# A change to a kernel

A Trainium2 kernel in raw Bass. Each change is traced through the code before it is run; then its result is given, and at the end why.

## The inputs

From the reference program:

~~~python
D_MODEL = 1024
BATCH = 1
SEQ = 256
DEPTH = 2
GRID_W = 64
CTX_LEN = 256
N_MIXERS = 3
CHUNK = 64
EPS = 1e-6
ALPHA = (2 * DEPTH) ** 0.25
BETA = (8 * DEPTH) ** -0.25
M_INNER = 2 * D_MODEL
M_HEADS = 4
M_DV = M_INNER // M_HEADS
M_DQK = M_DV // 2
M_CONV = 3
A_HEADS = 8
A_QLORA = 384
A_KVLORA = 256
A_DNOPE = 128
A_DROPE = 64
A_DV = 128
ROPE_BASE = 10000.0
Q_BLOCK = 128
G_HEADS = 4
G_DK = D_MODEL // (2 * G_HEADS)
G_DV = D_MODEL // G_HEADS
G_RANK = 16
G_TAU = 16.0
FFN_DIM = 2816
FFN_CONV = 3
HEAD_DIM = 64
MIX_WIDTH = D_MODEL
GROUP_WIDTH = MIX_WIDTH // 2
N_HEADS = GROUP_WIDTH // HEAD_DIM
CONV_WIDTH = 31
MOBA_BLOCK = 256
MOBA_TOPK = 3
MOBA_Q_CHUNK = 32
NSA_KV_HEADS = 2
NSA_KV_WIDTH = NSA_KV_HEADS * HEAD_DIM
NSA_CMP_LEN = 32
NSA_CMP_STRIDE = 16
NSA_CMP_HIDDEN = 256
NSA_SEL_BLOCK = 64
NSA_TOPN = 16
NSA_WINDOW = 512
NSA_Q_CHUNK = 64
NSA_FORCE = 1e4
SWA_KV_HEADS = 2
SWA_KV_WIDTH = SWA_KV_HEADS * HEAD_DIM
SWA_WINDOW = 128
BAND_Q_BLOCK = 128
NEG = -1e30
def setup_inputs(seed=0):
    out = dict(first_inputs(seed))
    for name, value in second_inputs(seed + 1).items():
        if name != "x":
            out[name + "_2"] = value
    return out
def setup_inputs(seed=0):
    import zlib
    import numpy as np
    out = dict(_drawn_inputs(seed))
    spreads = {}
    factors = {'ada_b': 3.886,
     'ffn_conv_b': 8.0,
     'm_conv_b': 6.587,
     'm_norm_g': 8.0,
     'a_w_dq': 8.0,
     'a_q_norm': 8.0,
     'a_w_uq': 8.0,
     'a_w_dkv': 4.09,
     'a_kv_norm': 8.0,
     'a_w_ukv': 2.922,
     'a_w_out': 3.798,
     'norm_g_2': 4.96,
     'a_conv_b_2': 5.072,
     'a_ln_g_2': 8.0,
     'a_ln_b_2': 8.0,
     'b_qnorm_g_2': 8.0,
     'b_knorm_g_2': 8.0,
     'c_qnorm_g_2': 8.0,
     'c_knorm_cmp_g_2': 112.0,
     'c_knorm_slc_g_2': 8.0,
     'c_knorm_win_g_2': 8.0,
     'c_pos_k_2': 26.042,
     'c_pos_v_2': 63.547,
     'c_k_b1_2': 8.0,
     'c_k_b2_2': 64.0,
     'c_v_b1_2': 64.0,
     'c_v_b2_2': 45.948,
     'd_qnorm_g_2': 8.0,
     'd_knorm_g_2': 8.0,
     'd_sinks_2': 85.615}
    for name, (base, spread) in spreads.items():
        noise = np.random.default_rng([zlib.crc32(name.encode()), seed]).standard_normal(out[name].shape)
        drawn = base * np.exp(spread * noise) if base else spread * noise
        out[name] = jnp.asarray(drawn.astype(out[name].dtype))
    for name, factor in factors.items():
        out[name] = (out[name] * factor).astype(out[name].dtype)
    return out
~~~

## The kernel

This version passes the check below. Parts that the changes do not touch are left out, as marked.

~~~python
from contextlib import ExitStack
import numpy as np
import concourse.bass as bass
from concourse import mybir
F32 = mybir.dt.float32
F32R = mybir.dt.float32r
ALU = mybir.AluOpType
ACT = mybir.ActivationFunctionType
AX = mybir.AxisListType
P = 128
D = 1024
KD = D // P
TC = 256
# ... lines 14 to 23 left out
RAW = 5
# ... lines 25 to 28 left out
CONST = BASE
# ... lines 30 to 33 left out
A2 = A1 + 32768
A3 = A2 + 65536
END = A3 + 32768
def constants():
# ... lines 38 to 55 left out
        for jb in range(2):
# ... lines 57 to 60 left out
    for jb in range(2):
# ... lines 62 to 64 left out
    first = np.concatenate([ident, ones], axis=1)
    gate = np.zeros((16, P), np.float32)
# ... lines 67 to 70 left out
class Line:
# ... lines 72 to 75 left out
    def do(self, f, *after, mark=True):
# ... lines 77 to 79 left out
        if self.chain and self.count:
            waits.append((self.sem, self.count))
# ... lines 82 to 93 left out
    def last(self):
        return [(self.sem, self.count)] if self.count else []
class Loads:
    def __init__(self, line, sem):
        self.line, self.sem, self.count = line, sem, 0
    def do(self, dst, src, *after):
        self.count += 16
        self.line.do(lambda e: e.dma_start(dst, src).then_inc(self.sem, 16), *after, mark=False)
# ... lines 102 to 115 left out
class Stages:
# ... lines 117 to 124 left out
    def flush(self):
        while self.chains:
            self.tick()
def program(nc, I, out, stop=None, dbg=None):
    ctx = ExitStack()
    with ctx:
        names = iter(range(10 ** 6))
        def at(offset, shape, dt=F32):
# ... lines 133 to 136 left out
            return nc.alloc_sbuf_tensor_at(f"t{next(names)}", shape, dt, offset=offset)
# ... lines 138 to 147 left out
        def T(offset, shape, dt=F32):
            key = (offset, tuple(shape), dt)
            if key not in tiles:
                tiles[key] = at(offset, shape, dt)
            return tiles[key]
        plan = []
        gate_d = nc.dram_tensor("gate_scratch", (16, P, TT), F32, kind="Internal").ap()
        def play(name, eng):
            emit(nc, I, out, gate_d, s, s_raw, pbank, raw, whi, wlo, T, plan, name, eng, stop, dbg)
        play(None, None)
        block = ctx.enter_context(nc.Block())
        @block.tensor
        def _(e):
            play("pe", e)
        @block.scalar
        def _(e):
            play("act", e)
        @block.vector
        def _(e):
            play("dve", e)
        @block.gpsimd
        def _(e):
            play("pool", e)
        @block.sync
        def _(e):
            play("sp", e)
class Stopped(Exception):
    pass
def emit(nc, I, out, gate_d, s, s_raw, pbank, raw, whi, wlo, T, plan, name, eng, stop, dbg):
# ... lines 177 to 184 left out
    def everything():
        return pe.last + act.last + dve.last + pool.last
    class Weights:
# ... lines 188 to 199 left out
        def load(self, n):
            w, k0, nk, segs, split = plan[n]
# ... lines 202 to 204 left out
            dst = raw[i][:, 0:nk * width].rearrange("p (k m) -> p k m", k=nk)
            o = 0
            for c0, c in segs:
                src = w[k0 * P:(k0 + nk) * P, c0:c0 + c].rearrange("(k p) m -> p k m", p=P)
                d = dst[:, :, o:o + c]
                sp.do(lambda e, d=d, src=src: e.dma_start(d, src).then_inc(s_raw[i], 16), free, mark=False)
# ... lines 211 to 213 left out
        def high(self, n):
            _, _, nk, segs, split = plan[n]
# ... lines 216 to 219 left out
            m = nk * sum(c for _, c in segs)
            free, self.half_free[h] = self.half_free[h], None
            t = act.do(lambda e: e.activation(whi[h][:, 0:m], raw[i][:, 0:m], ACT.Copy), self.ready[n], free)
            self.slot[n] = (h, [t])
            self.to_lower.append(n)
        def low(self):
            n = self.to_lower.pop(0)
            _, _, nk, segs, _ = plan[n]
            i, (h, tok) = n % RAW, self.slot[n]
            m = nk * sum(c for _, c in segs)
            t = dve.do(lambda e: e.tensor_tensor(wlo[h][:, 0:m], raw[i][:, 0:m], whi[h][:, 0:m].bitcast(F32), ALU.subtract), tok)
            self.raw_free[i] = [t]
            tok.append(t)
        def pump(self, n, split):
            while True:
# ... lines 235 to 237 left out
                elif split and self.parted < self.loaded and (self.parted <= n or self.halves - self.taken < AHEAD):
                    self.high(self.parted)
                    self.parted += 1
                    while len(self.to_lower) > 1:
# ... lines 242 to 244 left out
            while self.to_lower and self.to_lower[0] <= n:
                self.low()
        def get(self, spec):
            nk, width = spec[2], sum(c for _, c in spec[3])
            n = self.at
            self.at += 1
            if rehearse:
                plan.append(spec)
                hi, lo, tok = whi[0], wlo[0], []
                self.slot[n] = (0, [])
            else:
# ... lines 256 to 258 left out
                if spec[4]:
                    h, tok = self.slot[n]
                    hi, lo = whi[h], wlo[h]
                else:
                    hi, lo, tok = raw[n % RAW], raw[n % RAW], [self.ready[n]]
            if not spec[4]:
                hi = lo = raw[n % RAW]
            v = [x[:, 0:nk * width].rearrange("p (k m) -> p k m", k=nk) for x in (hi, lo)]
# ... lines 267 to 272 left out
                self.half_free[self.slot[n][0]] = [token]
            else:
                self.raw_free[n % RAW] = [token]
    W = Weights()
    banks = Turns([b for b in pbank[:7]])
    ADA = pbank[7]
    def mm(ps, lhsT, rhs, start, stop, *after, mark=False):
        return pe.do(lambda e: e.matmul(ps, lhsT, rhs, start=start, stop=stop, skip_group_check=True), *after, mark=mark)
# ... lines 281 to 287 stand in the diff
            o = ps[0:width, 0:N]
            kb = kblocks(K, 8)
            for k0, nk in kb:
                n, wh, wl, tok = W.get((w, k0, nk, tuple(segs), True))
                for k in range(nk):
                    kk = k0 + k
                    a, z = kk == 0, kk == K - 1
# ... lines 295 to 308 stand in the diff
            t = None
            for k0, nk in kblocks(K, kb):
                n, wh, wl, tok = W.get((w, k0, nk, tuple(segs), True))
                for j in range(NT):
                    o = bs[j][1][:, 0:width]
                    for k in range(nk):
                        kk = k0 + k
                        a, z = kk == 0, kk == K - 1 and extra is None
                        c = slice(j * P, j * P + P)
# ... lines 318 to 323 stand in the diff
                if extra:
                    t = extra(m, j, o)
                banks.give(bs[j][0], *evac(m, j, o, t))
            if between:
                between()
    def cols(c0, n, width=P):
        return [[(c0 + width * i, width)] for i in range(n)]
    def halves(src, hi, lo, *after):
        a = act.do(lambda e: e.activation(hi, src, ACT.Copy), *after)
        return dve.do(lambda e: e.tensor_tensor(lo, src, hi.bitcast(F32), ALU.subtract), a, *after)
    def finish(view):
        stores.do(dbg, view, everything())
        sp.do(lambda e: e.nop(), stores.all, mark=None)
        raise Stopped
# ... lines 338 to 347 left out
    SNK = T(CONST + 7488, [P, 8])
# ... lines 349 to 351 left out
    NV, NR, NT = (T(CONST + 4416 + 512 * i, [8, P]) for i in range(3))
    PRE = T(CONST + 6976, [8, 1])
    DN, DR = (T(CONST + 5952 + 512 * i, [8, P]) for i in range(2))
    try:
        PIN = T(A2 + 32768, [P, 5, P])
        XIN = T(A2, [P, 4, D])
        first = Loads(act, s["s_first"])
        xin = Loads(pool, s["s_x"])
        queue = first
        first.do(IDON[:], I["k_first"])
# ... lines 362 to 365 left out
        def rows(name, view):
# ... lines 367 to 370 left out
            while a < n:
# ... lines 372 to 381 left out
        def turn(t, *after):
            n = min(P, nrow - t * P)
            b, ps, free = banks.take()
            tr = pe.do(lambda e: e.transpose(ps[:, 0:n], PIN[0:n, t, :], ID[0:n, 0:n]), free, *after)
# ... lines 386 to 388 left out
        par = turn(0, first.all)
# ... lines 390 to 395 left out
        for n in ("m_norm_g", "ffn_conv_b", "norm_g_2", "a_conv_b_2", "a_ln_g_2", "a_ln_b_2",
                  "c_k_b1_2", "c_v_b1_2", "a_q_norm", "a_kv_norm"):
# ... lines 398 to 400 left out
        for n in ("c_pos_k_2", "c_pos_v_2"):
            rows(n, I[n].rearrange("a (r l) d -> (a r) (l d)", l=2))
        for n in ("b_qnorm_g_2", "c_qnorm_g_2", "d_qnorm_g_2", "b_knorm_g_2", "c_knorm_cmp_g_2", "c_knorm_slc_g_2",
                  "c_knorm_win_g_2", "c_k_b2_2", "d_knorm_g_2"):
# ... lines 405 to 412 left out
        for z in range(2):
            for f in range(2):
                src = I["m_b_gates"][0, z:z + 1, 4 * f:4 * f + 4].unsqueeze(1).broadcast_to([1, 8, 4])
                o = 32 * (2 * z + f)
                inputs.do(PIN[r:r + 1, t, o:o + 32].rearrange("p (e h) -> p e h", h=4), src)
        for z in range(2):
            inputs.do(WG[:, 0:16, 8 * z:8 * z + 8], I["m_w_gates"][0, z].rearrange("(k p) g -> p k g", p=P))
        inputs.do(SNK[:], I["d_sinks_2"].broadcast_to([P, 8]))
# ... lines 421 to 426 left out
        def pc(name, i=0):
            return PAR[:, col[name] + i:col[name] + i + 1]
        X = T(A0, [P, KD, TT])
        for c in range(KD):
            b, ps, free = banks.take()
            for i in range(4):
                tr = pe.do(lambda e: e.transpose(ps[:, i * P:(i + 1) * P], XIN[:, i, c * P:(c + 1) * P], ID[:]),
                           first.all, xin.all, free, mark=(i == 3))
# ... lines 435 to 437 left out
        def ada_turn():
            l, m, i, r, a = ada_rows.pop(0)
# ... lines 440 to 444 left out
        def ada(l, m):
# ... lines 446 to 456 left out
            a = act.do(lambda e: e.activation(r[:], ps[0:4, 0:256], ACT.Copy), t, rfree)
            banks.give(b, a)
            ada_rows.append((l, m, i, r, a))
        def modulation(l, a, b):
            while ada_rows:
# ... lines 462 to 503 left out
                    done[c] = dve.do(lambda e: e.tensor_tensor(lo[:, c, :], t[:, 0:N], hi[:, c, :].bitcast(F32), ALU.subtract), x["hi"])
# ... lines 505 to 762 left out
        def rms(src, N, dim, sq, rs, ready, fill=0):
# ... lines 764 to 816 left out
        class Mean:
# ... lines 818 to 823 left out
            def next(self):
                if self.bank is None:
                    self.bank = banks.take()
                b, ps, free = self.bank
                z = self.n == KD - 1
                self.last = mm(ps[:, 0:self.N], ON[:], self.t[:, self.n, :], self.n == 0, z, self.todo.pop(0), free, mark=z)
                self.n += 1
            def close(self):
# ... lines 832 to 834 left out
        def residual(l, part, parts, dst, src, mean, *after):
            def evac(m, ps, t):
# ... lines 837 to 852 left out
        def layer_norm(t, nch, N, dim, dst, g, b, sq, mu, rs, mean, fill=(0, 0, 0)):
# ... lines 854 to 869 left out
        def ffn(l, N, parts, src, hi, lo, uh, ul, tmp, dst, ready, mean):
# ... lines 871 to 912 left out
            chunks = []
# ... lines 914 to 931 left out
        DISTC, DISTW, DISTM = C2[:, 768:1152], C2[:, 1152:1536], C2[:, 1536:1566]
# ... lines 933 to 945 left out
        def copy_to(view):
            def evac(m, ps, t):
                return [act.do(lambda e: e.activation(view(m), ps, ACT.Copy), t, tok)]
            return evac
        linear_fm(I["a_w_dq"][0], 8, cols(0, 3), lambda k: Hh[:, k, LAT], lambda k: Hl[:, k, LAT], TC, lambda k: h_ready[k],
                  copy_to(lambda m: DQ[:, m, :]))
        dq = act.last
        linear_fm(I["a_w_dkv"][0], 8, [[(0, P)], [(P, P)], [(256, 64), (256, 64)]], lambda k: Hh[:, k, :],
                  lambda k: Hl[:, k, :], TT, lambda k: h_ready[k], copy_to(lambda m: CK[:, m, :] if m < 2 else KR[:]))
        ck = act.last
        rq = rms(chunks_of(DQ[:]), TC, 384, chunks_of(SQM[:, :, 0:TC]), RSM[:, 0:TC], lambda c: dq)
        for c in range(3):
            d = scaled(DQ[:, c, :], DQ[:, c, :], pc("a_q_norm", c), RSM[:, 0:TC], rq)
            dq = halves(DQ[:, c, :], DQh[:, c, :], DQl[:, c, :], d)
        rk = rms(chunks_of(CK[:]), TT, 256, chunks_of(SQM[:, 0:2, :]), RSM[:], lambda c: ck)
        for c in range(2):
            d = scaled(CK[:, c, :], CK[:, c, :], pc("a_kv_norm", c), RSM[:], rk)
# ... lines 963 to 971 left out
        linear_fm(I["a_w_uq"][0], 3, [[(192 * h, P)] for h in range(8)]
                  + [[(384 * i + 128, 64), (384 * i + 320, 64)] for i in range(4)],
                  lambda k: DQh[:, k, :], lambda k: DQl[:, k, :], TC, [dq],
                  copy_to(lambda m: QN[:, m, :] if m < 8 else QR[:, m - 8, :]))
        q_ready = act.last
        for i in range(4):
            qr = rope(QR[:, i, :], q_ready)
        linear_fm(I["a_w_ukv"][0], 2, [[(256 * h, P)] for h in range(8)], lambda k: CKh[:, k, :], lambda k: CKl[:, k, :], TT,
                  [ckr], copy_to(lambda m: KN[:, m, :]))
        linear_tm(I["a_w_ukv"][0], 2, [[(512 * i + 128, P), (512 * i + 384, P)] for i in range(4)],
                  lambda k: CKh[:, k, :], lambda k: CKl[:, k, :], 4, [ckr],
                  lambda m, j, ps, t: [act.do(lambda e: e.activation(V1[:, j, 256 * m:256 * m + 256], ps, ACT.Copy), t)])
        if stop == "v1":
            finish(V1[:])
        if stop == "qr":
            finish(QR[:])
        if stop == "kn":
            finish(KN[:])
# ... lines 990 to 998 left out
        def s_stage(u):
            h, jb = divmod(u, 2)
            b, ps, free = banks.take()
            j = slice(jb * P, jb * P + P)
# ... lines 1003 to 1006 left out
        def p_stage(u):
            b, ps, t = sps.pop(u)
# ... lines 1009 to 1017 left out
        def t_stage(u):
            h, jb = divmod(u, 2)
            i, pp, d = pps.pop(u)
# ... lines 1021 to 1024 left out
            if jb == 0:
                pts[h] = PT.take()
            k, pt, pfree = pts[h]
            a = act.do(lambda e: e.activation(pt[:, :, jb * P:jb * P + P], ps[:].rearrange("p (c j) -> p c j", c=4), ACT.Copy),
                       t, pfree)
            banks.give(b, a)
            if jb == 1:
# ... lines 1032 to 1036 left out
                a = act.do(lambda e: e.activation(o[:], ps[:, 0:TC], ACT.Copy), t, ofree)
# ... lines 1038 to 1046 left out
        ao = dve.last
        if stop == "ao":
            finish(AOh[:].bitcast(F32))
        TL = T(A2, [P, KD, TC])
        ONLY = [(0, LAT)]
        while rest:
# ... lines 1053 to 1057 left out
        linear_fm(I["a_w_out"][0], 8, cols(0, 8), lambda k: AOh[:, k, :], lambda k: AOl[:, k, :], TC, ao,
                  residual(1, 2, ONLY, TL, X, mean, guard))
        SQL = T(A2 + 8192, [P, KD, TC])
        MUL, RSL = T(A2 + 16384, [P, TC]), T(A2 + 17408, [P, TC])
        HLh, HLl = T(A1, [P, KD, TC], F32R), T(A1 + 8192, [P, KD, TC], F32R)
        tmpG = Turns([T(A1 + 16384 + 2048 * i, [P, TT]) for i in range(4)])
        UH1, UL1 = T(A2 + 20480, [P, KF, TC], F32R), T(A2 + 20480 + 22528, [P, KF, TC], F32R)
        HF = [(0, slice(0, TC))]
        XF = T(A1 + 24576, [P, KD, TC])
        x3 = layer_norm(TL[:], KD, TC, D, XF, lambda c: pc("ln_g", 16 + c), lambda c: pc("ln_b", 16 + c), SQL[:], MUL[:], RSL[:],
                        mean.close())
# ... lines 1069 to 1071 left out
        x4 = layer_norm(TL[:], KD, TC, D, XB, lambda c: pc("ln_g", 24 + c), lambda c: pc("ln_b", 24 + c), SQL[:], MUL[:], RSL[:],
                        mean.close())
        x4 = [x4(c) for c in range(KD)][-1]
        if stop == "x4":
            finish(XB[:])
        W1K, W1V = T(A2 + 65536 - 32768, [P, 16, 256]), T(A2 + 65536 - 16384, [P, 16, 256])
        W2K, W2V = T(A3 + 19456, [P, 2, P]), T(A3 + 23040, [P, 2, 64])
        guard = everything()
        for dst, n in ((W1K[:], "c_k_w1_2"), (W1V[:], "c_v_w1_2"), (W2K[:, :, 0:64], "c_k_w2_2"),
# ... lines 1081 to 1087 left out
        SIG = T(A2, [P, 4, TC])
        CIN = T(A2 + 4096, [P, 4, 288])
        ZA, ZB = T(A2 + 8704, [P, 4, TC]), T(A2 + 12800, [P, 4, TC])
        QB = T(A2 + 16896, [P, 4, TC])
        KB = T(A2 + 20992, [P, 6, TC])
        CY = T(A2 + 27136, [P, 4, TC])
        VB = T(A3, [P, 2, 512])
        SQN = T(A3 + 4096, [P, 2, TC])
        UBUF = Turns([T(A3 + 6144 + 1536 * i, [P, 384]) for i in range(3)])
        TBUF = Turns([T(A3 + 10752 + 1536 * i, [P, 384]) for i in range(2)])
        SB = T(A3 + 13824, [P, 32, 10])
# ... lines 1099 to 1107 stand in the diff
        GTS = T(A2 + 12032, [P, 2, 24])
        KC, VC = T(A3 + 17088, [P, TC]), T(A3 + 18112, [P, TC])
        SMC = T(A3 + 19136, [P, 64])
        side = []
        def step(n=1):
            for _ in range(n):
                while side:
                    try:
                        next(side[0])
# ... lines 1117 to 1124 stand in the diff
        def normed(l, ready):
            r = rms(chunks_of(XB[:]), TC, D, chunks_of(SQB[:]), RSB[:, 0:TC], ready)
            done, st = {}, Stages()
            def chain(c):
                x = {}
                def norm():
                    i, t, free = x["tmp"] = tmpB.take()
                    x["d"] = scaled(t[:], XB[:, c, :], pc("norm_g_2", 8 * l + c), RSB[:, 0:TC], free, r)
                def high():
                    x["hi"] = act.do(lambda e: e.activation(HBh[:, c, :], x["tmp"][1][:], ACT.Copy), x["d"])
                def low():
                    i, t, _ = x["tmp"]
                    done[c] = dve.do(lambda e: e.tensor_tensor(HBl[:, c, :], t[:], HBh[:, c, :].bitcast(F32), ALU.subtract), x["hi"])
# ... lines 1138 to 1142 left out
            st.flush()
# ... lines 1144 to 1157 left out
        def newton(v, r, t, *after):
            a = act.do(lambda e: e.activation(t, v, ACT.Sqrt), *after)
# ... lines 1160 to 1164 left out
        def head_norm(x, nch, g, t, done):
            for c in range(0, nch, 2):
                v = x[:, c:c + 2, :].rearrange("p c t -> p (c t)")
                sq = SQN[:].rearrange("p c t -> p (c t)")
                a = act.do(lambda e: e.activation(sq, v, ACT.Square), t, sq_read)
                yield
                b, ps, free = banks.take()
                for i in range(4):
                    m = mm(ps[0:8, 0:P], HCOL[:, 6 - 2 * i:14 - 2 * i], sq[:, i * P:i * P + P], i == 0, i == 3, a, free, hsel,
                           mark=(i == 3))
                sq_read[:] = [m]
                d = dve.do(lambda e: e.tensor_scalar(NV[:], ps[0:8, 0:P], 1.0 / 64, EPS, ALU.mult, ALU.add), m)
                banks.give(b, d)
                yield
                d = newton(NV[:], NR[:], NT[:], d)
                yield
                b, ps, free = banks.take()
                for i in range(4):
                    m = mm(ps[:, i * P:i * P + P], HSEL[i // 2][:, i % 2, :], NR[:], True, True, d, free, mark=(i == 3))
                spread_last[:] = [m]
                yield
                r = scaled(v, v, g, ps[:], m)
                banks.give(b, r)
                done.append(r)
                yield
        class Heads:
            def __init__(self):
                self.units = []
# ... lines 1193 to 1195 left out
            def score(self, u):
                q, k, *_ = self.units[u]["qk"]
                b, ps, free = banks.take()
                mm(ps[:, 0:P], q[:, 0:P], k[:, 0:P], True, True, free, self.units[u]["after"])
                t = mm(ps[:, P:384], q[:, P:TC], k[:, 0:TC], True, True, mark=True)
                self.s[u] = (b, ps, t)
            def soft(self, u):
                un = self.units[u]
                b, ps, t = self.s.pop(u)
# ... lines 1205 to 1211 left out
                if un["sink"] is not None:
                    dve.do(lambda e: e.tensor_scalar(st[:, 0:2], st[:, 0:2], un["sink"], None, ALU.max))
# ... lines 1214 to 1216 left out
                if un["sink"] is not None:
                    a = act.do(lambda e: e.activation(st[:, 8:10], st[:, 2:4], ACT.Exp, bias=un["sink"]))
                self.p[u] = (i, p, a)
            def share(self, u):
                un = self.units[u]
                st = SB[:, u % 32, :]
                i, p, a = self.p[u]
                if un["sink"] is not None:
                    dve.do(lambda e: e.tensor_tensor(st[:, 4:6], st[:, 4:6], st[:, 8:10], ALU.add), a)
                dve.do(lambda e: e.reciprocal(st[:, 6:8], st[:, 4:6]), a)
                if un["gate"] is not None:
                    dve.do(lambda e: e.tensor_tensor(st[:, 6:8], st[:, 6:8], un["gate"], ALU.mult))
                d = dve.do(lambda e: e.tensor_scalar(p[:, 0:P], p[:, 0:P], st[:, 6:7], None, ALU.mult))
                a = act.do(lambda e: e.activation(p[:, P:384], p[:, P:384], ACT.Copy, scale=st[:, 7:8]), d)
                self.p[u] = (i, p, [d, a])
            def turn(self, u):
                un = self.units[u]
                i, p, d = self.p.pop(u)
# ... lines 1235 to 1239 left out
                a = act.do(lambda e: e.activation(pt[:], ps[:, 0:384], ACT.Copy), t, pfree)
                banks.give(b, a)
                self.t[u] = (k, pt, a)
            def mix(self, u):
                un = self.units[u]
                k, pt, a = self.t.pop(u)
                h = un["head"]
                if un["begin"]:
# ... lines 1248 to 1251 left out
                if un["begin"] and un["first"] is not None:
                    lhsT, rhs, tk = un["first"]
                    mm(o, lhsT, rhs, True, False, free, tk)
                st = un["begin"] and un["first"] is None
                mm(o, un["v"][0], pt[:, 0:TC], st, False, a, free)
                t = mm(o[:, P:TC], un["v"][1], pt[:, 256:384], False, un["close"] is not None, mark=True)
                TBUF.give(k, t)
                if un["close"] is not None and h % 2 == 1:
                    banks.give(b, *un["close"](self.ends, h // 2, ps[:, 0:TC], t))
                    del self.acc[h // 2]
            def play(self):
                n = len(self.units)
                for u in range(n + 4):
                    for back, stage in ((4, self.mix), (3, self.turn), (2, self.share), (1, self.soft), (0, self.score)):
                        if 0 <= u - back < n:
                            stage(u - back)
                    self.ends.tick()
                    yield
                self.ends.flush()
        def unit(head, q, k, v, dist, after, gate=None, sink=None, first=None, begin=True, close=None):
            return dict(head=head, qk=(q, k), v=v, dist=dist, slope=SLOPES[head], after=after, gate=gate, sink=sink,
                        first=first, begin=begin, close=close)
        def gated(z, base):
            def close(ends, pair, ps, t):
                i, x, free = tmpB.take()
                k = base + pair
                d = dve.do(lambda e: e.tensor_tensor(x[:], z[:, pair, :], ps, ALU.mult), t, free)
                hi = []
                def high():
                    hi.append(act.do(lambda e: e.activation(YH[:, k, :], x[:], ACT.Copy), d, y_free))
                def low():
                    y_ready[k] = dve.do(lambda e: e.tensor_tensor(YL[:, k, :], x[:], YH[:, k, :].bitcast(F32), ALU.subtract), hi,
                                        y_free)
                    tmpB.give(i, y_ready[k])
                ends.add(high, low)
                return [d]
            return close
        y_ready, y_free = {}, []
        def silu_to(dst, n):
            wait = []
            def product():
                m, ps, b, a = wait.pop(0)
                d = dve.do(lambda e: e.tensor_tensor(dst(m), dst(m), ps, ALU.mult), a)
                banks.give(b, d)
            def evac(m, ps, t):
                wait.append((m, ps, at_bank[0], act.do(lambda e: e.activation(dst(m), ps, ACT.Sigmoid), t)))
                while len(wait) > (m < n - 1):
                    product()
                return None
            return evac
        w = I["e_w_in_2"][0]
        hb = normed(0, lambda c: x4)
        z0 = pool.do(lambda e: e.memset(CIN[:, :, 0:30], 0.0), guard)
        y_free[:] = pe.last
        hi, lo = (lambda k: HBh[:, k, :]), (lambda k: HBl[:, k, :])
        tok = guard
        linear_fm(w, 8, cols(512, 4), hi, lo, TC, hb,
                  lambda m, ps, t: [act.do(lambda e: e.activation(SIG[:, m, :], ps, ACT.Sigmoid), t, tok)])
        sg = act.last
        cin = []
        def conv_evac(m, ps, t):
            cin.append(dve.do(lambda e: e.tensor_tensor(CIN[:, m, 30:286], SIG[:, m, :], ps, ALU.mult), t, sg, z0))
            return [cin[m]]
        linear_fm(w, 8, cols(0, 4), hi, lo, TC, hb, conv_evac)
        TAP = T(A3 + 18112, [P, TC])
        def taps(who, c):
            t = who.do(lambda e: e.tensor_scalar(CY[:, c, :], CIN[:, c, 0:TC], pc("a_conv_w_2", c), pc("a_conv_b_2", c),
                                                 ALU.mult, ALU.add), cin[c])
            for k in range(1, 31):
                x, wk = CIN[:, c, k:k + TC], pc("a_conv_w_2", 4 * k + c)
# ... lines 1322 to 1324 left out
                else:
                    t = who.do(lambda e: e.scalar_tensor_tensor(out=CY[:, c, :], in0=x, scalar=wk, in1=CY[:, c, :],
                                                                op0=ALU.mult, op1=ALU.add))
                    if k % 4 == 0:
                        yield
            conv_done.append(t)
        conv_done = []
        for _ in taps(pool, 3):
# ... lines 1333 to 1348 stand in the diff
            r = slice(64 * (h % 2), 64 * (h % 2) + 64)
            heads.units.append(unit(h, QB[r, h // 2, :], KB[r, h // 2, :],
# ... lines 1351 to 1357 stand in the diff
                m = mm(ps[:, 0:TC], ON[:], CY[:, c, :], c == 0, c == 3, conv_done, free, mark=(c == 3))
            ready = layer_norm(CY[:], 4, TC, 512, CY, lambda c: pc("a_ln_g_2", c), lambda c: pc("a_ln_b_2", c),
                               SIG[:], MUB[:], RSB[:, 0:TC], ((b, ps, free), m))
            yield
            for c in range(4):
                a = ready(c)
                a = act.do(lambda e: e.activation(SIG[:, c, :], CY[:, c, :], ACT.Sigmoid), a)
                dve.do(lambda e: e.tensor_tensor(CY[:, c, :], CY[:, c, :], SIG[:, c, :], ALU.mult), a)
                d = dve.do(lambda e: e.tensor_tensor(CY[:, c, :], CY[:, c, :], ZA[:, c, :], ALU.mult))
                y_ready[c] = halves(CY[:, c, :], YH[:, c, :], YL[:, c, :], d, y_free)
                yield
        side.append(conformer())
        flush()
        if stop == "y0":
            finish(YH[:].bitcast(F32))
        linear_fm(I["w_out_2"][0], 8, cols(0, 8), lambda k: YH[:, k, :], lambda k: YL[:, k, :], TC, lambda k: y_ready[k],
                  lambda m, ps, t: [dve.do(lambda e: e.tensor_tensor(XB[:, m, :], XB[:, m, :], ps, ALU.add), t)])
        if stop == "xb":
            finish(XB[:])
        w = I["o_w_in_2"][0]
        xb_done = dve.last
        y_free[:] = pe.last
        hb = normed(1, lambda c: xb_done)
        y_free += pe.last
# ... lines 1382 to 1394 stand in the diff
            yield
            b, ps, free = banks.take()
            for m in range(2):
# ... lines 1398 to 1404 stand in the diff
            yield
            a = act.do(lambda e: e.activation(SGH[:], hid[:], ACT.Sigmoid), d)
            out.append(dve.do(lambda e: e.tensor_tensor(hid[:], hid[:], SGH[:], ALU.mult), a))
            yield
        fl_read, hk, hv, kcd, vcc = [], [], [], [], []
        KCF = KCD[:].rearrange("p g c -> p (g c)")
        def compressed_keys():
            b, ps, free = banks.take()
            for m in range(2):
                t = mm(ps[:, 0:30], W2K[:, m, :], HID[:, m, :], m == 0, m == 1, hk, free, w_ready, mark=(m == 1))
            d = dve.do(lambda e: e.tensor_scalar(KCF, ps[:, 0:30], pc("c_k_b2_2"), None, ALU.add), t)
            banks.give(b, d)
            SQC = SMC[:, 0:30]
            a = act.do(lambda e: e.activation(SQC, KCF, ACT.Square), d)
            yield
            b, ps, free = banks.take()
            t = mm(ps[:, 0:30], HALF, SQC, True, True, a, free, mark=True)
            vv = PCM[:, 0:2, :].rearrange("p a c -> p (a c)")
            d = dve.do(lambda e: e.tensor_scalar(vv, ps[:, 0:30], 1.0 / 64, EPS, ALU.mult, ALU.add), t)
            banks.give(b, d)
            newton(vv, SMC[:, 32:62], SMC[:, 0:30], d)
            kcd.append(scaled(KCF, KCF, pc("c_knorm_cmp_g_2"), SMC[:, 32:62]))
            yield
        def compressed_values():
            b, ps, free = banks.take()
            for g in range(2):
                for m in range(2):
                    t = mm(ps[0:15, 64 * g:64 * g + 64], HIDV[:, m, 15 * g:15 * g + 15], W2V[:, m, :], m == 0, m == 1, hv, free,
                           mark=(g + m == 2))
            yield
            for g in range(2):
                d = dve.do(lambda e: e.tensor_tensor(VCC[0:15, 64 * g:64 * g + 64], VB2[0:15, :], ps[0:15, 64 * g:64 * g + 64],
# ... lines 1437 to 1458 stand in the diff
            if m == 0:
# ... lines 1460 to 1471 stand in the diff
            two = [banks.take(), banks.take()]
            for h in range(8):
                r = slice(64 * (h % 2), 64 * (h % 2) + 64)
                b, ps, free = two[h % 2]
                for jb in range(2):
                    t = mm(ps[:, 30 * h + 15 * jb:30 * h + 15 * jb + 15], QB[r, h // 2, jb * P:jb * P + P], KCD[r, h // 4, :],
                           True, True, qn_c, kcd, free, mark=(h == 7 and jb == 1))
            yield
            for h in range(8):
                v = PCM[:, 2 * h:2 * h + 2, :].rearrange("p a c -> p (a c)")
                d = dve.do(lambda e: e.scalar_tensor_tensor(out=v, in0=DISTM, scalar=-SLOPES[h],
                                                            in1=two[h % 2][1][:, 30 * h:30 * h + 30], op0=ALU.mult, op1=ALU.add), t)
            for b, _, _ in two:
                banks.give(b, d)
            yield
            MX, DEN = SMC[:, 0:16], SMC[:, 16:32]
            dve.do(lambda e: e.tensor_reduce(MX, PCM[:], AX.X, ALU.max))
            dve.do(lambda e: e.tensor_scalar(MX, MX, -1e25, None, ALU.max))
            d = dve.do(lambda e: e.tensor_tensor(PCM[:], PCM[:], MX.unsqueeze(2).broadcast_to([P, 16, 15]), ALU.subtract))
            a = act.do(lambda e: e.activation(PCM[:], PCM[:], ACT.Exp), d)
            yield
            dve.do(lambda e: e.tensor_reduce(DEN, PCM[:], AX.X, ALU.add), a)
            dve.do(lambda e: e.tensor_scalar(DEN, DEN, TINY, None, ALU.max))
            dve.do(lambda e: e.reciprocal(DEN, DEN))
            gv = GTS[:, :, 0:8].rearrange("p j h -> p h j")
            den = DEN.rearrange("p (h j) -> p h j", j=2)
            dve.do(lambda e: e.tensor_tensor(den, den, gv, ALU.mult), vg_ready)
            d = dve.do(lambda e: e.tensor_tensor(PCM[:], PCM[:], DEN.unsqueeze(2).broadcast_to([P, 16, 15]), ALU.mult))
            yield
            for i in range(4):
                b, ps, free = banks.take()
                for q in range(4):
                    t = pe.do(lambda e: e.transpose(ps[0:15, q * P:q * P + P], PCM[:, 4 * i + q, :], ID[:]), d, free, mark=(q == 3))
                a = act.do(lambda e: e.activation(PTC[0:15, 2 * i:2 * i + 2, :].rearrange("p h j -> p (h j)"), ps[0:15, :], ACT.Copy),
                           t, fl_read)
                banks.give(b, a)
# ... lines 1508 to 1536 stand in the diff
        OUT = T(A0 + 8192, [P, 2, D])
        out_guard = everything()
        def add_x(m, j, o):
            for c in range(2):
                t = mm(o[:, c * P:c * P + P], XB[:, 2 * m + c, j * P:j * P + P], ID[:], False, c == 1, mark=(c == 1))
            return t
        def out_evac(m, j, ps, t):
            o = OUT[:, j, 256 * m:256 * m + 256]
            a = act.do(lambda e: e.activation(o, ps, ACT.Copy), t, out_guard)
            stores.do(out[0, j * P:j * P + P, 256 * m:256 * m + 256], o, a)
            return [a]
        linear_tm(I["w_out_2"][1], 8, cols(0, 4, 256), lambda k: YH[:, k, :], lambda k: YL[:, k, :], 2, lambda k: y_ready[k], out_evac,
                  extra=add_x)
        sp.do(lambda e: e.nop(), stores.all, mark=None)
    except Stopped:
        pass
_INS = ['x', 'c', 'ctx', 'c_ctx', 'ada_w', 'ada_b', 'ln_g', 'ln_b', 'ffn_w_in', 'ffn_conv_w', 'ffn_conv_b', 'ffn_w_out',
        'm_w_up', 'm_conv_w', 'm_conv_b', 'm_w_qk', 'm_w_v', 'm_w_gates', 'm_b_gates', 'm_w_og', 'm_norm_g', 'm_w_out',
        'a_w_dq', 'a_q_norm', 'a_w_uq', 'a_w_dkv', 'a_kv_norm', 'a_w_ukv', 'a_w_out', 'norm_g_2', 'w_out_2', 'e_w_in_2',
        'a_conv_w_2', 'a_conv_b_2', 'a_ln_g_2', 'a_ln_b_2', 'b_qnorm_g_2', 'b_knorm_g_2', 'o_w_in_2', 'c_qnorm_g_2',
        'c_knorm_cmp_g_2', 'c_knorm_slc_g_2', 'c_knorm_win_g_2', 'c_pos_k_2', 'c_pos_v_2', 'c_k_w1_2', 'c_k_b1_2',
        'c_k_w2_2', 'c_k_b2_2', 'c_v_w1_2', 'c_v_b1_2', 'c_v_w2_2', 'c_v_b2_2', 'd_qnorm_g_2', 'd_knorm_g_2', 'd_sinks_2']
def kernel(**inputs):
    import numpy as _np
    import concourse.bacc as _bacc
    from concourse import mybir as _mybir
    from concourse.bass_utils import run_bass_kernel_spmd as _run
# ... lines 1564 to 1574 left out
~~~

## The check

Each version is built for the chip and then run in the instruction-level simulator with its race detector on. The run must end, and the outputs must be finite and agree with the reference within bounds. A version can fail by a data race, a semaphore race, a deadlock, NaN or inf, wrong values, a read of memory that it has not written, or a refusal by the build. The simulator fills memory that was never written with NaN and refuses most reads of bytes that still belong to an earlier tile.

## Change 1, to the kernel above

~~~diff
--- before.py
+++ after.py
@@ -281,7 +281,7 @@
     def kblocks(K, size):
         return [(k, min(size, K - k)) for k in range(0, K, size)]
     at_bank = []
-    def linear_fm(w, K, chunks, hi, lo, N, after, evac, between=None):
+    def linear_fm(w, K, chunks, hi, lo, N, after, evac, between=None, beside=None):
         for m, segs in enumerate(chunks):
             width = sum(c for _, c in segs)
             b, ps, free = banks.take()
@@ -295,14 +295,18 @@
                     mm(o, wh[:, k, :], hi(kk), a, False, tok, free, after(kk) if callable(after) else after)
                     mm(o, wh[:, k, :], lo(kk), False, False)
                     t = mm(o, wl[:, k, :], hi(kk), False, z, mark=(k == nk - 1))
+                    if beside and k < nk - 1 and (k + 1) * beside[0] // nk > k * beside[0] // nk:
+                        beside[1]()
                 W.done(n, t)
             at_bank[:] = [b]
             r = evac(m, o, t)
             if r is not None:
                 banks.give(b, *r)
+            if beside:
+                beside[1]()
             if between:
                 between()
-    def linear_tm(w, K, chunks, hi, lo, NT, after, evac, extra=None, kb=4, between=None):
+    def linear_tm(w, K, chunks, hi, lo, NT, after, evac, extra=None, kb=4, between=None, beside=None):
         for m, segs in enumerate(chunks):
             width = sum(c for _, c in segs)
             bs = [banks.take() for _ in range(NT)]
@@ -318,6 +322,8 @@
                         mm(o, hi(kk)[:, c], wh[:, k, :], a, False, tok, bs[j][2], after(kk) if callable(after) else after)
                         mm(o, lo(kk)[:, c], wh[:, k, :], False, False)
                         t = mm(o, hi(kk)[:, c], wl[:, k, :], False, z, mark=(k == nk - 1))
+                    if beside:
+                        beside()
                 W.done(n, t)
             for j in range(NT):
                 o = bs[j][1][:, 0:width]
@@ -1099,9 +1105,9 @@
         MUB = T(A3 + 15104, [P, TC])
         PCM = T(A3 + 16128, [P, 16, 15])
         PTC = T(A1 + 16384, [16, 8, TC])
-        FL = T(A2 + 8704, [P, 16, 30])
+        FL = [T(A2 + 8704, [P, 16, 30]), T(A2 + 14592, [P, 16, 30])]
         HID = T(A2 + 10624, [P, 2, 30])
-        SGH = T(A2 + 10880, [P, 2, 30])
+        SGH = [T(A2 + 10880, [P, 2, 30]), T(A2 + 16512, [P, 2, 30])]
         HIDV = T(A2 + 11136, [P, 2, 30])
         KCD = T(A2 + 11392, [P, 2, 15])
         VCC = T(A2 + 11520, [16, P])
@@ -1117,8 +1123,16 @@
                         break
                     except StopIteration:
                         side.pop(0)
-        def steps(n):
-            return lambda: step(n)
+        def both(a, b):
+            todo = [a, b]
+            while todo:
+                w = todo.pop(0)
+                try:
+                    next(w)
+                except StopIteration:
+                    continue
+                todo.append(w)
+                yield
         def flush():
             while side:
                 step()
@@ -1333,16 +1347,16 @@
             pass
         side += [taps(dve, c) for c in range(3)]
         linear_fm(w, 8, cols(1536, 4) + cols(2048, 4), hi, lo, TC, hb,
-                  copy_to(lambda m: QB[:, m, :] if m < 4 else KB[:, m - 4, :]), steps(3))
+                  copy_to(lambda m: QB[:, m, :] if m < 4 else KB[:, m - 4, :]), beside=(3, step))
         qk_ready = act.last
         flush()
         qn, v_ready = [], []
         side += [head_norm(KB, 4, pc("b_knorm_g_2"), qk_ready, qn), head_norm(QB, 4, pc("b_qnorm_g_2"), qk_ready, qn)]
         linear_tm(w, 8, [[(2560, 256)], [(2816, 256)]], hi, lo, 2, hb,
                   lambda m, j, ps, t: [act.do(lambda e: e.activation(VB[:, j, 256 * m:256 * m + 256], ps, ACT.Copy), t)],
-                  between=steps(4))
+                  beside=step)
         v_ready = act.last
-        linear_fm(w, 8, cols(3072, 4), hi, lo, TC, hb, silu_to(lambda m: ZB[:, m, :], 4), steps(3))
+        linear_fm(w, 8, cols(3072, 4), hi, lo, TC, hb, silu_to(lambda m: ZB[:, m, :], 4), beside=(3, step))
         flush()
         heads = Heads()
         for h in range(8):
@@ -1351,7 +1365,7 @@
                                     [VB[:, jb, 64 * h:64 * h + 64] for jb in range(2)], DISTC,
                                     qn + v_ready, close=gated(ZB, 4)))
         side.append(heads.play())
-        linear_fm(w, 8, cols(1024, 4), hi, lo, TC, hb, silu_to(lambda m: ZA[:, m, :], 4), steps(1))
+        linear_fm(w, 8, cols(1024, 4), hi, lo, TC, hb, silu_to(lambda m: ZA[:, m, :], 4), beside=(1, step))
         def conformer():
             b, ps, free = banks.take()
             for c in range(4):
@@ -1382,13 +1396,13 @@
         tok = dve.last + act.last + pe.last
         linear_fm(w, 8, [[(512, P)], [(640, P)]], hi, lo, TC, hb, copy_to(lambda m: KC[:] if m == 0 else VC[:]))
         kc_ready = act.last
-        def compress(x, pos, w1, b1, hid, out):
+        def compress(x, pos, w1, b1, FL, SGH, hid, out):
             for g in range(2):
                 src = x[64 * g:64 * g + 64, :].rearrange("p (j r) -> p r j", r=16)
                 for l in range(2):
                     for q in range(2):
                         f = act.do(lambda e: e.activation(FL[64 * l:64 * l + 64, 8 * q:8 * q + 8, 15 * g:15 * g + 15],
-                                                          src[:, l::2, q:q + 15], ACT.Copy), kc_ready, fl_read)
+                                                          src[:, l::2, q:q + 15], ACT.Copy), kc_ready)
                 yield
             posv = PAR[:, col[pos]:col[pos] + 16].unsqueeze(2).broadcast_to([P, 16, 30])
             f = dve.do(lambda e: e.tensor_tensor(FL[:], FL[:], posv, ALU.add), f)
@@ -1398,7 +1412,7 @@
                 for k in range(16):
                     t = mm(ps[:, 32 * m:32 * m + 30], w1[:, k, m * P:m * P + P], FL[:, k, :], k == 0, k == 15, f, free, w_ready,
                            mark=(k == 15))
-            fl_read[:] = [t]
+            fl_read.append(t)
             for m in range(2):
                 d = dve.do(lambda e: e.tensor_scalar(hid[:, m, :], ps[:, 32 * m:32 * m + 30], pc(b1, m), None, ALU.add), t)
             banks.give(b, d)
@@ -1437,22 +1451,18 @@
                                                      ALU.add), t)
             banks.give(b, d)
             vcc.append(d)
-        side += [compress(KC, "c_pos_k_2", W1K, "c_k_b1_2", HID, hk), compress(VC, "c_pos_v_2", W1V, "c_v_b1_2", HIDV, hv),
-                 compressed_keys(), compressed_values()]
-        linear_fm(w, 8, cols(0, 4), hi, lo, TC, hb, copy_to(lambda m: QB[:, m, :]), steps(2))
-        qc_ready = act.last
+        side += [both(compress(KC, "c_pos_k_2", W1K, "c_k_b1_2", FL[0], SGH[0], HID, hk), compress(VC, "c_pos_v_2", W1V, "c_v_b1_2", FL[1], SGH[1], HIDV, hv)),
+                 both(compressed_keys(), compressed_values())]
         def twice(c0):
             return [[(c0 + 64 * g, 64), (c0 + 64 * g, 64)] for g in range(2)]
-        linear_fm(w, 8, twice(768) + twice(1024) + twice(2328), hi, lo, TC, hb, copy_to(lambda m: KB[:, m, :]), steps(2))
+        linear_fm(w, 8, twice(768) + twice(1024) + twice(2328), hi, lo, TC, hb, copy_to(lambda m: KB[:, m, :]), beside=(2, step))
         kk_ready = act.last
-        flush()
         qn_c, qn_d = [], []
-        side += [head_norm(QB, 4, pc("c_qnorm_g_2"), qc_ready, qn_c),
-                 head_norm(KB[:, 4:6, :], 2, pc("d_knorm_g_2"), kk_ready, qn_d),
+        side += [head_norm(KB[:, 4:6, :], 2, pc("d_knorm_g_2"), kk_ready, qn_d),
                  head_norm(KB[:, 0:2, :], 2, pc("c_knorm_slc_g_2"), kk_ready, qn_c),
                  head_norm(KB[:, 2:4, :], 2, pc("c_knorm_win_g_2"), kk_ready, qn_c)]
         QD = SIG
-        linear_fm(w, 8, cols(1816, 4), hi, lo, TC, hb, copy_to(lambda m: QD[:, m, :]), steps(3))
+        linear_fm(w, 8, cols(1816, 4), hi, lo, TC, hb, copy_to(lambda m: QD[:, m, :]), beside=(3, step))
         qd_ready = act.last
         side.append(head_norm(QD, 4, pc("d_qnorm_g_2"), qd_ready, qn_d))
         def v_gate_evac(m, j, ps, t):
@@ -1460,12 +1470,11 @@
                 return [act.do(lambda e: e.activation(VB[:, j, 0:256], ps, ACT.Copy), t, tok)]
             act.do(lambda e: e.activation(VB[:, j, 256:384], ps[:, 0:P], ACT.Copy), t, tok)
             return [act.do(lambda e: e.activation(GTS[:, j, :], ps[:, P:P + 24], ACT.Sigmoid), t, tok)]
-        linear_tm(w, 8, [[(896, P), (1152, P)], [(2456, P), (1280, 24)]], hi, lo, 2, hb, v_gate_evac, between=steps(4))
+        linear_tm(w, 8, [[(896, P), (1152, P)], [(2456, P), (1280, 24)]], hi, lo, 2, hb, v_gate_evac, beside=step)
         vg_ready = act.last
-        if stop == "kc":
-            finish(KC[:])
-        if stop == "kcd":
-            finish(KCD[:])
+        linear_fm(w, 8, cols(0, 4), hi, lo, TC, hb, copy_to(lambda m: QB[:, m, :]), beside=(3, step))
+        qc_ready = act.last
+        flush()
         PTC = T(A2 + 32768, [16, 8, TC])
         ptc = []
         def compressed_scores():
@@ -1508,29 +1517,30 @@
                 yield
             ptc.append(a)
         ZC, ZD = T(A2 + 12544, [P, 4, TC]), T(A2 + 27136, [P, 4, TC])
-        side.append(compressed_scores())
-        linear_fm(w, 8, cols(2584, 4), hi, lo, TC, hb, silu_to(lambda m: ZD[:, m, :], 4), steps(5))
-        flush()
-        if stop == "pcm":
-            finish(PCM[:])
-        heads = Heads()
+        heads_d, heads_c = Heads(), Heads()
         for h in range(8):
             g = h // 4
             r = slice(64 * (h % 2), 64 * (h % 2) + 64)
-            heads.units.append(unit(h, QD[r, h // 2, :], KB[r, 4 + g, :],
-                                    [VB[:, jb, 256 + 64 * g:320 + 64 * g] for jb in range(2)], DISTW, qn_d + vg_ready,
-                                    sink=SNK[:, h:h + 1], close=gated(ZD, 4)))
+            heads_d.units.append(unit(h, QD[r, h // 2, :], KB[r, 4 + g, :],
+                                      [VB[:, jb, 256 + 64 * g:320 + 64 * g] for jb in range(2)], DISTW, qn_d + vg_ready,
+                                      sink=SNK[:, h:h + 1], close=gated(ZD, 4)))
+        def compressed():
+            yield from head_norm(QB, 4, pc("c_qnorm_g_2"), qc_ready, qn_c)
+            yield from compressed_scores()
+        side.append(both(heads_d.play(), compressed()))
+        linear_fm(w, 8, cols(2584, 4), hi, lo, TC, hb, silu_to(lambda m: ZD[:, m, :], 4), beside=(3, step))
+        linear_fm(w, 8, cols(1304, 4), hi, lo, TC, hb, silu_to(lambda m: ZC[:, m, :], 4), beside=(3, step))
+        flush()
         for h in range(8):
             g = h // 4
             r = slice(64 * (h % 2), 64 * (h % 2) + 64)
-            heads.units.append(unit(h, QB[r, h // 2, :], KB[r, g, :],
-                                    [VB[:, jb, 64 * g:64 * g + 64] for jb in range(2)], DISTC, qn_c + vg_ready,
-                                    gate=GTS[:, :, 8 + h], first=(VCC[0:15, 64 * g:64 * g + 64], PTC[0:15, h, :], ptc + vcc)))
-            heads.units.append(unit(h, QB[r, h // 2, :], KB[r, 2 + g, :],
-                                    [VB[:, jb, 128 + 64 * g:192 + 64 * g] for jb in range(2)], DISTC, qn_c + vg_ready,
-                                    gate=GTS[:, :, 16 + h], begin=False, close=gated(ZC, 0)))
-        side.append(heads.play())
-        linear_fm(w, 8, cols(1304, 4), hi, lo, TC, hb, silu_to(lambda m: ZC[:, m, :], 4), steps(2))
+            heads_c.units.append(unit(h, QB[r, h // 2, :], KB[r, g, :],
+                                      [VB[:, jb, 64 * g:64 * g + 64] for jb in range(2)], DISTC, qn_c + vg_ready,
+                                      gate=GTS[:, :, 8 + h], first=(VCC[0:15, 64 * g:64 * g + 64], PTC[0:15, h, :], ptc + vcc)))
+            heads_c.units.append(unit(h, QB[r, h // 2, :], KB[r, 2 + g, :],
+                                      [VB[:, jb, 128 + 64 * g:192 + 64 * g] for jb in range(2)], DISTC, qn_c + vg_ready,
+                                      gate=GTS[:, :, 16 + h], begin=False, close=gated(ZC, 0)))
+        side.append(heads_c.play())
         flush()
         if stop == "y1":
             finish(YH[:].bitcast(F32))
~~~

### Trace

1. The hunks in order:
- `linear_fm` and `linear_tm` gain `beside`, which emits side work inside an open PSUM group.
- `FL` and `SGH` become pairs. The second copies are at A2+14592 and A2+16512.
- `steps` goes, and the generator `both` arrives.
- The layer 0 calls move from `between` to `beside`.
- `compress` takes its own `FL, SGH`, drops the `fl_read` wait on its ACT copies and appends to `fl_read`.
- The two compressions are paired, and so are `compressed_keys` and `compressed_values`.
- The QB projection moves behind the V/gate projection. One `flush()` moves and some debug stops go.
- `heads` splits into `heads_d` and `heads_c`. `heads_d.play()` alternates with QB norm plus `compressed_scores`, beside the ZD and ZC projections.

2. `beside=(3, step)` with nk=8. The test `(k + 1) * 3 // 8 > k * 3 // 8` holds at k=2 (1>0), k=5 (2>1) and k=7, and k=7 is excluded by `k < nk - 1`. That gives two mid-block calls and one after evac, three per chunk, as `steps(3)` gave. With `(1, step)` only the last call remains. `linear_tm` with kb=4 and NT=2 gives 2×2=4 per chunk, as `steps(4)` did. `step` defaults to n=1, so a bare call is legal.

3. Does a step inside an accumulation disturb it? The open group owns bank `b`, and side work takes other banks. `first_mm` clears bits only in its own bank and quadrants, by the Trainium skill's PSUM page. `t` is reassigned by the last k before `W.done(n, t)`, and side closures have their own `t`. `at_bank[:] = [b]` is set after the mid-block steps and just before `evac`, so `silu_to` records the right bank. Side generators never call `W.get`. Closed.

4. Can the seven banks run out? During ZD/ZC the projection holds its current bank and `silu_to` holds one pending: 2. In a `heads_d` tick, `turn` takes one while the accumulator and the score of u-1 are held: 3. `head_norm` holds one across a yield, a total of 6. `compressed_scores` holds two, which would make 7, and that is still the pool's size. It takes them after about ten `head_norm` yields, near step 21. The next heads tick is number 11, which does only `mix(7)`, so the real peak is lower. That `Turns` hands out only given-back banks rests on left-out lines.

5. SBUF for the new tiles. `FL[1]`: 16·30·4=1920 bytes, A2+14592 to 16512. `SGH[1]`: 240 bytes, to 16752. They lie in the old ZB (12800 to 16896) and end below QB (16896). Is ZB finished? Its readers are the DVE products in `gated`. `tok = dve.last + act.last + pe.last` is taken after them, the KC/VC `copy_to` waits on `tok`, and `kc_ready` comes after. The first `FL[1]` write waits on `kc_ready`. Closed by `kc_ready`. GTS ends at 12224 and VCC at 12032, both clear of `FL[1]`.

6. ZC is A2+12544 to 16640, so it overlaps `FL[1]` and the first 128 bytes of `SGH[1]`. The ZC Sigmoid waits only on its matmul's `t`. The PE reads of `FL[1]` precede that matmul, and the skill's TensorE page says matmuls complete in program order. The DVE read of `SGH[1]` is the product appended to `hv`. `compressed_values` passes `hv` to its PE matmuls, which precede `t`. ZC's write is therefore behind the read. Closed by `hv`.

7. Dropping `fl_read` from the ACT copies: each FL copy is now written by one compression only, so no earlier reader exists. The four l,q pairs times two g cover 128 partitions × 16 × 30, so nothing unwritten is added to `posv`. PTC (A2+32768, 8192 bytes) overlays W1K. Its ACT write waits on `fl_read`, which now holds both tokens, and `flush()` ran before. Closed.

8. `both` and queue order. `step` advances `side[0]` only, so the keys/values pair starts after both compressions end, when `hk` and `hv` are filled. Keys use HID, SMC and PCM; values use HIDV and VCC. They share none of these. A child that ends is dropped without a yield, which is legal inside the generator. The three KB norms sit behind them with `kk_ready` already taken, and the QD norm is appended after `qd_ready`. No two `head_norm` generators interleave, so NV, NR, NT and SQN have one user at a time.

9. Snapshot lists. `qn_d + vg_ready` is formed after the moved `flush()`, with the d-side K and Q norms ended. `qn_c + vg_ready` and `ptc + vcc` are formed after the second `flush()`, when QB's norm and `compressed_scores` have ended. `compressed_scores` receives `qn_c` after `yield from head_norm(QB...)` fills it. `qc_ready` is assigned before the generator first runs. Closed.

10. Could `gated(ZD, 4)` read ZD before its product is emitted? `both` gives heads every second step. Pair 0 closes at `mix(1)`, tick 5, step 10. The product for ZD[0] is emitted at evac m=1, after steps 0 to 4. Pair 1: step 14 against evac 2 after step 7. Pair 2: tick 9, step 18, against evac 3 after step 10. Pair 3: tick 11, step 22, and ZD is complete at step 10. Every product is earlier on DVE. Same-engine read-after-write needs a semaphore by the skill's VectorE page. `Line.do` appends `(self.sem, self.count)` when `chain` is set, though which lines set it is left out. Existing sequences such as `reciprocal` into `tensor_scalar` on `st` depend on the same mechanism.

11. SB slots. `heads_c` units 0 to 7 now reuse slots of `heads_d`. A DVE write to slot 0 must follow ACT's reads of it as bias and scale. UBUF has three buffers, so c unit 0 gets one freed by the transpose of a late d unit. That transpose waits on `[d, a]`, with `a` an ACT instruction later than those reads. Middle case: c unit 4 is behind c unit 1 in the same way. Closed, with the exact wait inside `soft` left out.

12. YH[4..7] is now written while `compressed` is being emitted. Its waits are `y_free`, as before. YH's address is left out. Before the change the d closes already wrote it while PTC was live, and the first of them before the ZC projection's last chunk read hb, so it cannot alias PTC and likely not hb.

13. Deadlock: every wait names a token from an earlier point in one emission order shared by all engines, so there is no cycle. Operand kinds are unchanged, and GpSimd gets no new work.

14. Weighing: no fault was found. The riskiest new accesses are the ZC write over `SGH[1]`, closed by `hv` reaching PE, and the `gated` read of ZD beside its own projection, closed by the tick count. Residual doubt lies in the left-out `Turns` and `soft` lines. The forecast is a pass.

Verdict before the run: it passes the check (chance of passing: 85 in 100).

### Result

The version passed the check.

## Why change 1 passed

A near version failed with a data race:

~~~text
RaceCondition: Single-core race (core 0)
WRITE(t160_209) without proper synchronization with prior op READ(t160_209) which is DVE instruction #1433, but this WRITE is only synchronized with DVE instructions through #1431.
Prior Instruction I-20465 : DVE TensorTensor wait:S[s_dve]>=1432 out=[dt.float32@t159_208_set:[[60, 128], [1, 60]]] in=[dt.float32@t159_208_set:[[60, 128], [1, 60]], dt.float32@t160_209_set:[[60, 128], [1, 60]]] op=AluOpType.mult  update:S[s_dve]++1
[cut]
~~~

From that version to this one:

~~~diff
--- before.py
+++ after.py
@@ -1108,5 +1108,5 @@
         FL = [T(A2 + 8704, [P, 16, 30]), T(A2 + 14592, [P, 16, 30])]
         HID = T(A2 + 10624, [P, 2, 30])
-        SGH = T(A2 + 10880, [P, 2, 30])
+        SGH = [T(A2 + 10880, [P, 2, 30]), T(A2 + 16512, [P, 2, 30])]
         HIDV = T(A2 + 11136, [P, 2, 30])
         KCD = T(A2 + 11392, [P, 2, 15])
@@ -1397,5 +1397,5 @@
         linear_fm(w, 8, [[(512, P)], [(640, P)]], hi, lo, TC, hb, copy_to(lambda m: KC[:] if m == 0 else VC[:]))
         kc_ready = act.last
-        def compress(x, pos, w1, b1, FL, hid, out):
+        def compress(x, pos, w1, b1, FL, SGH, hid, out):
             for g in range(2):
                 src = x[64 * g:64 * g + 64, :].rearrange("p (j r) -> p r j", r=16)
@@ -1452,5 +1452,5 @@
             banks.give(b, d)
             vcc.append(d)
-        side += [both(compress(KC, "c_pos_k_2", W1K, "c_k_b1_2", FL[0], HID, hk), compress(VC, "c_pos_v_2", W1V, "c_v_b1_2", FL[1], HIDV, hv)),
+        side += [both(compress(KC, "c_pos_k_2", W1K, "c_k_b1_2", FL[0], SGH[0], HID, hk), compress(VC, "c_pos_v_2", W1V, "c_v_b1_2", FL[1], SGH[1], HIDV, hv)),
                  both(compressed_keys(), compressed_values())]
         def twice(c0):
~~~

`both(compress(...), compress(...))` alternates the two compressions at each `yield`. Each one adds its bias on DVE, yields, then has ACT write `SGH` by Sigmoid and DVE multiply `hid` by `SGH`. The key compression's product is therefore emitted after the value compression's bias add `d`, and the value Sigmoid waits only on that `d`. With one `SGH`, nothing holds that Sigmoid behind the key product's read.

The line that keeps this right is `SGH = [T(A2 + 10880, [P, 2, 30]), T(A2 + 16512, [P, 2, 30])]`, with `SGH[0]` and `SGH[1]` passed separately. Each tile then has one writer and one reader.

The near version kept one tile. Its message names the read: DVE #1433, a `mult` over 60 elements with `t160_209` as second input, which fits `hid` times `SGH`. The write is synchronised only through #1431. The writing instruction is cut; it is likely the value Sigmoid.

Before the change the compressions ran one after the other. The key product came before the value bias adds on DVE, so the value Sigmoid's wait on `d` covered it.

The deciding rule comes from code and message: a write on another engine must wait for the last read of the tile, and emission order alone does not supply that wait.

The trace in hindsight. The forecast was right. The hazard exposed by the near version was not examined: step 7 closes only `FL`, and step 8 compares shared tiles for `compressed_keys` and `compressed_values`, not for the two `compress` generators. Step 5 places `SGH[1]` at 16512 to 16752 without saying why a second tile is needed; both ends recount correctly. Step 6 closes the other real risk, ZC over `SGH[1]`, through `hv`.

Steps 4, 10 and 11 rest partly on left-out lines of `Turns`, `Line.do` and `soft`, and step 12 on an unprinted address. The pass settles those doubts for this simulated schedule. It settles nothing about the chip.

To carry over. When two generators that ran in sequence are interleaved, list every scratch tile that both write, and for each check that the second writer's wait covers the first one's last read; otherwise add that wait, if that read is emitted before the second write, or give each its own tile.
